# A change to a kernel

A Trainium2 kernel in raw Bass. Each change is traced through the code before it is run; then its result is given, and at the end why.

## The inputs

From the reference program:

~~~python
D_MODEL = 1024
BATCH = 1
SEQ = 512
DEPTH = 2
DEC_BATCH = 8
DEC_SEQ = 8
PAST_LEN = 1024
PAGE_SIZE = 128
N_A = DEPTH // 2
N_B = DEPTH - N_A
A_HEADS = 8
A_DK = 128
A_DV = 128
A_QK = A_HEADS * A_DK
A_VD = A_HEADS * A_DV
QKV_W = 2 * A_QK + A_VD
A_IN = QKV_W + A_VD + 2 * A_HEADS
A_CONV = 4
A_CHUNK = 64
B_HEADS = 8
B_DH = 64
B_VD = 2 * B_DH
B_QD = 2 * B_HEADS * B_DH
B_KVD = B_QD + B_HEADS * B_VD
ROPE_THETA = 10000.0
Q_BLOCK = 128
D_FF = 2816
F_CONV = 3
EPS = 1e-6
kernel_name = 'yoco_gdn_diffattn_convffn_step'
_drawn_inputs = setup_inputs
def setup_inputs(seed: int = 0) -> dict:
    key = jax.random.key(seed)
    ks = iter(jax.random.split(key, 40))
    f32 = jnp.float32
    def nrm(shape, scale):
        return jax.random.normal(next(ks), shape, f32) * scale
    def gain(shape):
        return 1.0 + nrm(shape, 0.02)
    n_pages = PAST_LEN // PAGE_SIZE
    n_used = DEC_BATCH * n_pages
    n_pool = n_used + max(n_used // 4, 1)
    page_table = jax.random.permutation(next(ks), n_pool)[:n_used].reshape(
        DEC_BATCH, n_pages).astype(jnp.int32)
    A = jax.random.uniform(next(ks), (N_A, A_HEADS), f32, 1.0, 16.0)
    dt = jnp.exp(jax.random.uniform(next(ks), (N_A, A_HEADS), f32, math.log(1e-3), math.log(1e-1)))
    return {
        'x_prompt': nrm((BATCH, SEQ, D_MODEL), 1.0),
        'x_sample': nrm((DEC_BATCH, DEC_SEQ, D_MODEL), 1.0),
        'state_delta': nrm((N_A, DEC_BATCH, A_HEADS, A_DK, A_DV), 0.1),
        'state_dconv': nrm((N_A, DEC_BATCH, A_CONV - 1, QKV_W), 1.0),
        'state_fconv': nrm((DEPTH, DEC_BATCH, F_CONV - 1, D_FF), 1.0),
        'cache_k': nrm((n_pool, PAGE_SIZE, 2 * B_HEADS, B_DH), 1.0),
        'cache_v': nrm((n_pool, PAGE_SIZE, B_HEADS, B_VD), 1.0),
        'page_table': page_table,
        'a_norm': gain((N_A, D_MODEL)),
        'a_w_in': nrm((N_A, D_MODEL, A_IN), D_MODEL ** -0.5),
        'a_conv_w': nrm((N_A, A_CONV, QKV_W), A_CONV ** -0.5),
        'a_A_log': jnp.log(A),
        'a_dt_bias': dt + jnp.log(-jnp.expm1(-dt)),
        'a_o_gain': gain((N_A, A_DV)),
        'a_w_out': nrm((N_A, A_VD, D_MODEL), A_VD ** -0.5),
        'kv_norm': gain((D_MODEL,)),
        'w_kv': nrm((D_MODEL, B_KVD), D_MODEL ** -0.5),
        'b_norm': gain((N_B, D_MODEL)),
        'b_w_q': nrm((N_B, D_MODEL, B_QD), D_MODEL ** -0.5),
        'b_lambda': nrm((N_B, 4, B_DH), 0.1),
        'b_subln': gain((N_B, B_VD)),
        'b_w_out': nrm((N_B, B_HEADS * B_VD, D_MODEL), (B_HEADS * B_VD) ** -0.5),
        'f_norm': gain((DEPTH, D_MODEL)),
        'f_w_up': nrm((DEPTH, D_MODEL, 2 * D_FF), D_MODEL ** -0.5),
        'f_conv_w': nrm((DEPTH, F_CONV, D_FF), F_CONV ** -0.5),
        'f_w_down': nrm((DEPTH, D_FF, D_MODEL), D_FF ** -0.5),
        'final_norm': gain((D_MODEL,)),
    }
def setup_inputs(seed=0):
    import zlib
    import numpy as np
    out = dict(_drawn_inputs(seed))
    spreads = {}
    factors = {'a_o_gain': 3.75, 'kv_norm': 2.85, 'b_norm': 5.566, 'b_subln': 6.295, 'final_norm': 2.79}
    for name, (base, spread) in spreads.items():
        noise = np.random.default_rng([zlib.crc32(name.encode()), seed]).standard_normal(out[name].shape)
        drawn = base * np.exp(spread * noise) if base else spread * noise
        out[name] = __import__('jax').numpy.asarray(drawn.astype(out[name].dtype))
    for name, factor in factors.items():
        out[name] = (out[name] * factor).astype(out[name].dtype)
    return out
~~~

## The kernel

This version passes the check below. Parts that the changes do not touch are left out, as marked.

~~~python
from contextlib import ExitStack
import concourse.bass as bass
from concourse import mybir
F32 = mybir.dt.float32
FR = mybir.dt.float32r
I32 = mybir.dt.int32
ALU = mybir.AluOpType
ACT = mybir.ActivationFunctionType
AX = mybir.AxisListType
P = 128
D = 1024
KB = D // P
SEQ = 512
NS = 8
TS = 8
ST = NS * TS
T = SEQ + ST
HALF = T // 2
TD = T + ST
NT = SEQ // P
H = 8
# ... lines 22 to 26 left out
FF = 2816
NF = FF // P
# ... lines 29 to 34 stand in the diff
SF = CF - 1 + TS
LA = SEQ + CA - 1 + NS * SA
LF = SEQ + CF - 1 + NS * SF
RA = NS * (CA - 1) + CA
RF = NS * (CF - 1) + CF
TA = (NS + 1) * (CA - 1)
# ... lines 41 to 47 stand in the diff
C_CAUSAL = 1424
C_NEW = 1552
# ... lines 50 to 52 left out
C_END = 2706
O_BASE = 16512
# ... lines 55 to 58 left out
O_C = O_RB + T
O_SM = O_C + 2720
O_S = O_SM + 1100
O_NT = O_S + H * P
O_W = O_NT + 2 * KB * TD
O_R = O_W + 12288
END = 53144
def yoco_step(nc, io):
# ... lines 67 to 73 left out
    with ctx:
        placed = {}
        def place(off, n, dtype):
            assert off + n <= END, (off, n)
            before = off % 8
            if (off, n, dtype) not in placed:
                placed[off, n, dtype] = nc.alloc_sbuf_tensor_at(
                    f"{'r' if dtype is FR else 'f'}{off}_{n}", [P, before + n], dtype,
                    offset=O_BASE + 4 * (off - before))
            return placed[off, n, dtype][:, before:before + n]
        pages = nc.alloc_sbuf_tensor_at("pages", [1, NS * NPG], I32, offset=O_BASE + 4 * END)
        PS = ctx.enter_context(nc.psum_tensor("PS", [P, 8, 512], F32))
        def sem(name):
            return ctx.enter_context(nc.semaphore(name))
# ... lines 88 to 98 left out
        def at(off, *shape):
            n = size(shape)
            return shaped(place(off, n, F32), shape)
        def at_r(off, *shape):
            n = size(shape)
            return shaped(place(off, n, FR), shape)
        def as_f(off, *shape):
            n = size(shape)
            return shaped(place(off, n, FR).bitcast(F32), shape)
# ... lines 108 to 112 left out
        C = at(O_C, C_END)
        ident, ones = C[:, C_ID:C_ID + P], C[:, C_ONE:C_ONE + P]
        S = at(O_S, H, P)
        sm = [O_SM]
        def small(*shape):
            v = at(sm[0], *shape)
            n = 1
            for s in shape:
                n *= s
            sm[0] += n
            assert sm[0] <= O_S
            return v
# ... lines 125 to 127 left out
        one = small(1)
# ... lines 129 to 132 left out
        sp1, sp2, sp3 = small(NT + 1, H), small(NT + 1, H), small(NT + 1, H)
        betaS, gateS = small(4), small(4)
        rt = small(NT + 1)
        lamv = at(O_R + 14000, 4, 64)
        lamt = at(O_R + 14256, 2, 64)
        lams = small(2)
        lame = small(2)
        nlam = small(1)
        rowc = small(1)
        gx16 = small(4, 16)
# ... lines 143 to 150 stand in the diff
                self.n = n
                if raw is None:
                    raw = off
                else:
                    off -= n * w
                self.raw = [at(raw + i * w, KB, cols) for i in range(n)]
                self.raw2 = [at(raw + i * w, w) for i in range(n)]
                self.hi = [at_r(off + (n + 2 * i) * w, KB, cols) for i in range(n)]
                self.lo = [at_r(off + (n + 2 * i + 1) * w, KB, cols) for i in range(n)]
                self.hi2 = [at_r(off + (n + 2 * i) * w, w) for i in range(n)]
                self.lo2 = [at_r(off + (n + 2 * i + 1) * w, w) for i in range(n)]
                self.hi_f = [as_f(off + (n + 2 * i) * w, w) for i in range(n)]
# ... lines 163 to 168 left out
        X = at(oq, NT + 1, D)
# ... lines 170 to 189 left out
        o = O_R
        actH, actH_f, actL = at_r(o, 8, T), as_f(o, 8, T), at_r(o + 8 * T, 8, T); o += 16 * T
# ... lines 192 to 196 left out
        assert o <= O_R + 15862
        rowsF = at(O_R + 15862, FF)
# ... lines 199 to 227 stand in the diff
            "ld_c", "ld_x", "ld_g", "ld_ra", "ld_sm", "ld_ab", "ld_pt"))
        ld_in = [sem(f"ld_in{n}") for n in range(2)]
# ... lines 230 to 235 left out
        ld_kp = [sem(f"ld_kp{n}") for n in range(NPG)]
        ld_vp = [sem(f"ld_vp{n}") for n in range(NPG)]
        out_s, out_k = sem("out_s"), [sem("out_k0"), sem("out_k1")]
        out_rows = sem("out_rows")
# ... lines 240 to 266 left out
        s_gx, s_vexp, s_decay = sem("s_gx"), sem("s_vexp"), sem("s_decay")
        s_out = sem("s_out")
# ... lines 269 to 278 stand in the diff
        W_IN, W_WO, W_UP, W_KV = 0, [32, 120], [40, 128], 108
        X_A, X_Z, X_F, X_KV, X_O = 0, 8, [16, 40], 24, 32
        def one_of(i, n=1):
            return slice(i * n, (i + 1) * n) if isinstance(i, int) else bass.ds(i * n, n)
        def halves(bank):
            return PS[:, bank:bank + 2, 0:HALF]
        def two(v):
            return v.rearrange("p (a b) -> p a b", a=2)
        def bc(v, n):
            return v.unsqueeze(2).to_broadcast([v.shape[0], v.shape[1], n])
        def bu(v, n):
            return v.unsqueeze(1).to_broadcast([v.shape[0], n, v.shape[1]])
        def u4(v):
            return v.rearrange("p (u c) -> p u c", u=4)
        class Chain:
            def __init__(self, eng, s):
                self.eng, self.s, self.n, self.off = eng, s, 0, 0
            def link(self, ins):
                self.n += 1
                ins.then_inc(self.s, 1)
                self.eng.wait_ge(self.s, self.off + self.n)
            def enter(self, off):
                self.off, self.at = off, self.n
            def leave(self, per, count):
                assert self.n - self.at == per, (self.n - self.at, per)
                self.n, self.off = self.at + per * count, 0
# ... lines 305 to 310 left out
        def turns(groups):
            if len(groups) == 1:
                return [(r, groups[0]) for r in range(1, ROUNDS + 1)]
            first, second = groups
# ... lines 315 to 325 left out
        def _(sp):
# ... lines 327 to 380 left out
            def ffn(l):
# ... lines 382 to 413 left out
                sp.dma_start(p_fconv[l, 0], rowsF[0:CF - 1, :]).then_inc(out_rows, 16)
                sp.dma_start(s_fconv[l].rearrange("s r c -> (s r) c"), rowsF[CF - 1:TF, :]).then_inc(out_rows, 16)
# ... lines 416 to 418 left out
            def out_kv(n):
                c = n % 2
                for t in range(NT + 1):
                    rows = P if t < NT else ST
                    m = 5 * c + t
                    if n < 2:
                        sp.wait_ge(rope_done, m + 1)
                        src, s = tok[m % 2][0:rows, :], out_k[m % 2]
                        kd, sd = p_k, s_k
                    else:
                        sp.wait_ge(v_done, m + 1)
                        src, s = (Vp[:, t, c * 512:(c + 1) * 512] if t < NT else Vn[0:ST, c * 512:(c + 1) * 512]), out_s
                        kd, sd = p_v, s_v
                    dst = (kd[0].rearrange("t h d -> t (h d)")[t * P:(t + 1) * P, c * 512:(c + 1) * 512] if t < NT
                           else sd.rearrange("s t h d -> (s t) (h d)")[:, c * 512:(c + 1) * 512])
                    sp.dma_start(dst, src).then_inc(s, 16)
# ... lines 435 to 438 left out
                    out_kv((n - 3) // 2)
            sp.wait_ge(kv_mm, 30)
# ... lines 441 to 466 stand in the diff
                sp.wait_ge(yt_evac, t + 1)
                rows = P if t < NT else ST
                dst = y_prompt[0, t * P:(t + 1) * P, :] if t < NT else y_sample.rearrange("s t d -> (s t) d")
                sp.dma_start(dst, ytok[t % 2][0:rows, :]).then_inc(out_y[t % 2], 16)
            sp.wait_ge(out_y[0], 16 * 3)
            sp.wait_ge(out_y[1], 16 * 2)
            sp.wait_ge(out_rows, 16 * 6)
# ... lines 474 to 477 left out
        def _(pe):
            def mm(out, lhsT, rhs, start=True, stop=True):
                return nc.tensor.matmul(out, lhsT, rhs, start=start, stop=stop)
            def tr(out, in_, n=P):
                return nc.tensor.transpose(out, in_, ident[0:n, 0:n])
# ... lines 483 to 486 left out
            tr(PS[:, 0, 48:50], rowsH[0:2, 0:P], 2).then_inc(ct_done, 1)
# ... lines 488 to 492 left out
            for m in range(KB):
# ... lines 494 to 498 left out
                tr(PS[:, b + 1, 0:ST], X[0:ST, NT, m * P:(m + 1) * P], ST).then_inc(xt_done, 1)
# ... lines 500 to 591 left out
            def delta(groups, it, sample):
# ... lines 593 to 599 left out
                for r, g in turns(groups):
                    G = gA if g == 0 else gB
# ... lines 602 to 760 left out
            def kv_turn(r):
                rows = P if r % 5 < NT else ST
                pe.wait_ge(rope_done, r + 1)
                if r >= 2:
                    pe.wait_ge(kt_ev, r - 1)
# ... lines 766 to 789 left out
                            kv_turn({1: 4, 2: 9, 5: 14}[n])
# ... lines 791 to 900 stand in the diff
                    pe.wait_ge(hn_ln, H + m - 1)
# ... lines 902 to 905 left out
            channels3(4, woutB, W_WO[1], oh, ol, B_WO[1])
# ... lines 907 to 919 left out
        def _(dve):
            V = nc.vector
            ch = Chain(dve, dve_ch)
            link = ch.link
            def copy(out, in_):
                return V.tensor_copy(out, in_)
            def tt(out, a, b, op):
                return V.tensor_tensor(out, a, b, op)
# ... lines 928 to 1033 left out
            def delta(groups, it, sample):
                for r, g in turns(groups):
                    if r not in R_DVE:
                        continue
                    G = gA if g == 0 else gB
# ... lines 1039 to 1232 left out
            def rope(r, m, t, c):
# ... lines 1234 to 1251 left out
                tt(tok[r % 2][0:rows, :], ra[0:rows, :], rbb[0:rows, :], ALU.add).then_inc(rope_done, 1)
            for n in range(6):
                for q in (2 * n + 2, 2 * n + 3):
                    if q < 12:
                        gain_in(q)
                if n in (0, 1, 4, 5):
# ... lines 1258 to 1351 stand in the diff
                tt(ol[:, m, :], OT[:, m, :], oh_f[:, m, :], ALU.subtract).then_inc(xl_ready, 1)
            for m in range(H):
                dve.wait_ge(hn_rb, H + m + 1)
                V.scalar_tensor_tensor(OT[:, m, :], OT[:, m, :], hgT[:, 1:2], sqo[:, m, :], ALU.mult, ALU.mult
# ... lines 1356 to 1362 left out
            for t in range(NT + 1):
# ... lines 1364 to 1367 left out
                copy(two(ytok[t % 2][0:rows, :]), PS[0:rows, 2 + 2 * (t % 2):4 + 2 * (t % 2), :]).then_inc(yt_evac, 1)
        @block.scalar
        def _(act):
            A = nc.scalar
            ch = Chain(act, act_ch)
            link = ch.link
            def f(out, in_, func, **kw):
                return A.activation(out, in_, func, **kw)
            def copy(out, in_):
                return A.activation(out, in_, ACT.Copy)
# ... lines 1378 to 1442 left out
            def delta(groups, it, sample):
                for g in groups:
                    G = gA if g == 0 else gB
# ... lines 1446 to 1456 left out
                for r, g in turns(groups):
                    if r not in R_ACT:
                        continue
                    G = gA if g == 0 else gB
# ... lines 1461 to 1561 left out
            def turned(r):
                t, c = r % 5, (r // 5) % 2
                dst = KTp if r < 10 else QT
# ... lines 1565 to 1575 stand in the diff
                    act.wait_ge(ft_done, FT - 3 + 2 * n)
# ... lines 1577 to 1580 left out
            act.wait_ge(out_rows, 16 * 4)
            for n in range(6):
# ... lines 1583 to 1587 left out
                if n in (2, 3):
                    for t in range(NT + 1):
                        rows = P if t < NT else ST
                        act.wait_ge(kv_mm, 5 * n + t + 1)
                        c = slice((n - 2) * 512, (n - 1) * 512)
                        dst = Vp[:, t, c] if t < NT else Vn[0:ST, c]
                        A.activation(dst, PS[0:rows, t, :], ACT.Copy, scale=rt[0:rows, t:t + 1]).then_inc(v_done, 1)
# ... lines 1595 to 1597 left out
                if 2 * n + 3 < 12:
# ... lines 1599 to 1661 stand in the diff
                f(sqo[:, m, :], OT[:, m, :], ACT.Square).then_inc(hn_sq, 1)
            for m in range(H):
                act.wait_ge(hn_mm, H + m + 1)
                f(two(sqo[:, m, :]), halves(2 * (m % 2)), ACT.Ln, bias=eps, scale=1.0 / P).then_inc(hn_ln, 1)
            act.wait_ge(hn_ln, 2 * H)
            for m in range(H):
                f(sqo[:, m, :], sqo[:, m, :], ACT.Exp, scale=-0.5).then_inc(hn_rb, 1)
            for m in range(H):
                act.wait_ge(hn_out, H + m + 1)
                copy(oh[:, m, :], OT[:, m, :]).then_inc(xh_ready, 1)
# ... lines 1672 to 1675 left out
        def _(pool):
            G_ = nc.gpsimd
            ch = Chain(pool, pool_ch)
            link = ch.link
            def copy(out, in_):
                return G_.tensor_copy(out, in_)
            def mul(out, a, b):
                return G_.tensor_tensor(out, a, b, ALU.mult)
            def take_wait():
                link(mul(tick, eps, eps))
# ... lines 1686 to 1725 left out
            with pool.Fori(0, NQ // 2) as i:
                ch.enter(2 * i)
                for n in range(2):
# ... lines 1729 to 1732 left out
                    dst = tailA[:, bass.ds(2 * i + n, 1), :].rearrange("p a b -> p (a b)")
# ... lines 1734 to 1740 left out
            def delta(groups, it, sample):
                cp = C_SAMPLE if sample else C_PROMPT
                M = [C[:, cp + P * n:cp + P * (n + 1)] for n in range(4)]
                for g in groups:
                    G = gA if g == 0 else gB
# ... lines 1746 to 1751 left out
                    for s, hq in ((KS, H),):
# ... lines 1753 to 1755 left out
                        else:
                            src = qkvT[:, hq + 4 * g:hq + 4 * g + 4, bass.ds(it * P, P)]
                            dst = u4(G[:, s, :])
                        copy(dst, src).then_inc(stgP[g], 1)
                    mul(u4(G[:, GX, :]), bu(M[0], 4), bc(gt, P)).then_inc(stgP[g], 1)
                for r in R_POOL:
                    for g in groups:
                        G = gA if g == 0 else gB
# ... lines 1764 to 1811 left out
            def ffn(l):
# ... lines 1813 to 1815 left out
                def refill(i, n, t):
                    pool.wait_ge(w_hi, 4 * i + (W_UP[l] + t + n + 5))
                    G_.tensor_tensor(upW.lo2[n], upW.raw2[n], upW.hi_f[n], ALU.subtract).then_inc(w_lo, 1)
                for p in range(3):
                    with pool.Fori(0, NB[p] // 2) as i:
                        ch.enter(2 * i)
                        for n in range(2):
# ... lines 1823 to 1825 left out
                            take_wait()
                            dst = tailF[:, bass.ds(2 * i + (FB[p] + n), 1), :].rearrange("p a b -> p (a b)")
# ... lines 1828 to 1836 left out
                        ch.leave(2, NB[p] // 2)
# ... lines 1838 to 1841 left out
            for n in range(12):
                if n < 2:
                    pool.wait_ge(ft_done, FT - 2 + 2 * n)
# ... lines 1845 to 1878 stand in the diff
            ffn(1)
def constants():
# ... lines 1881 to 1924 left out
        args.append(nc.dram_tensor(name, a.shape, mybir.dt.from_np(a.dtype), kind="ExternalInput").ap())
# ... lines 1926 to 1928 left out
    for n, shape in enumerate(_OUTS):
# ... lines 1930 to 1933 left out
~~~

## The check

Each version is built for the chip and then run in the instruction-level simulator with its race detector on. The run must end, and the outputs must be finite and agree with the reference within bounds. A version can fail by a data race, a semaphore race, a deadlock, NaN or inf, wrong values, a read of memory that it has not written, or a refusal by the build. The simulator fills memory that was never written with NaN and refuses most reads of bytes that still belong to an earlier tile.

## Change 1, to the kernel above

~~~diff
--- before.py
+++ after.py
@@ -29,6 +29,7 @@
 PAST = 1024
 PAGE = 128
 NPG = PAST // PAGE
+KRING = 4
 EPS = 1e-6
 LAM_INIT = 0.8 - 0.6 * 0.7408182206817179
 SA = CA - 1 + TS
@@ -41,7 +42,7 @@
 TF = (NS + 1) * (CF - 1)
 FB, NB, FT = (0, 8, 16), (8, 8, 6), 2 * NF + 3 * KB
 TB = (0, 24, 48)
-DELTA_LINKS, DELTA_ACT, DELTA_POOL, PROMPT_LINKS = 28, 8, 8, 20
+DELTA_LINKS, DELTA_ACT, DELTA_POOL = 28, 8, 8
 C_ID, C_ONE, C_PROMPT, C_SAMPLE = 0, 128, 256, 768
 C_SAME = 1280
 C_SEQ16 = 1408
@@ -143,8 +144,8 @@
         egS = small(4, 16)
         taps = [small(RA) for _ in range(2)]
         gs = [[small(12), small(12), small(8), small(8), small(4), small(4), small(4)] for _ in range(2)]
-        mx, nmx, lsum, rl = small(4, 2), small(4, 2), small(4, 2), small(4, 2)
-        dmx, dnm, dl, drl = small(2), small(1), small(2), small(2)
+        nmx, lsum, cmix = small(4, 2), small(4, 2), small(4)
+        dnm, dl, drl = small(1), small(1), small(1)
         class Slots:
             def __init__(self, off, n, cols, raw=None):
                 w = KB * cols
@@ -199,29 +200,30 @@
         kvW = Slots(O_W, 2, 256)
         o = O_R
         KTp = at(o, H, SEQ); Vp = at(o + 4096, NT, D)
-        KT = at(o, H, PAST); woutB = Slots(o, 2, P); o += 8192
-        QT = at(o, H, T); oh, oh_f = at_r(o, H, T), as_f(o, H, T); o += H * T
-        OT = at(o, H, T); ol = at_r(o, H, T)
+        woutB = Slots(o, 2, P); o += 8192
+        QT = at(o, H, T); OT = at(o, H, T); ol = at_r(o, H, T)
+        o += H * T
+        oh, oh_f = at_r(o, H, T), as_f(o, H, T)
+        Kr = at(o, KRING, D)
+        QD, QD_all = at(o + KRING * D, 2, 144), at(o + KRING * D, 288)
+        sel = at(o + KRING * D + 288, ST)
         tok = [at(o, 512), at(o + 512, 512)]
         ra, rbb = at(o + 1024, 512), at(o + 1536, 512)
         cosr, sinr = at(o + 2048, NT + 1, 64), at(o + 2368, NT + 1, 64)
         o += H * T
         KTn = at(o, H, ST); o += H * ST
         Vn = at(o, D); o += D
-        Kr = at(O_NT + 4608, NPG, D)
-        Vr = at(O_NT + 12800, NPG, D)
         o = O_NT
-        QZ = at(o, NT, 2, P); o += 1024
+        KT = at(o, H, PAST); o += H * PAST
+        Vr = at(o, NPG, D); o += NPG * D
         Pm = [at(o + n * 1024, 2, 512) for n in range(2)]; o += 2048
         Am = [at(o + n * 512, 512) for n in range(2)]; o += 1024
+        dg = [at(o + n * P, P) for n in range(2)]; o += 256
+        Pd = at(o, PAST + ST); o += PAST + ST
+        PTd = at(o, NPG + 1, P); o += (NPG + 1) * P
+        Od = at(o, 2 * P); o += 256
+        assert o <= O_R
         ATm = [at(O_S + n * 512, 512) for n in range(2)]
-        om = [at(o + n * P, P) for n in range(2)]; o += 256
-        QD = at(O_NT, 2, 144)
-        QD_all = at(O_NT, 288)
-        Pd = at(O_NT + 1152, PAST + ST)
-        PTd = at(O_NT + 2304, NPG + 1, P)
-        sel = at(O_NT + 3456, ST)
-        Od = at(O_NT + 3584, 2 * P)
         sqo = at(O_NT + 4608, H, T)
         ytok = [at(O_R + n * D, D) for n in range(2)]
         ld_c, ld_x, ld_g, ld_ra, ld_sm, ld_ab, ld_pt = (sem(n) for n in (
@@ -269,10 +271,12 @@
         kv_mm, rope_read, rope_done, v_done, kt_tr, kt_ev = (sem(n) for n in (
             "kv_mm", "rope_read", "rope_done", "v_done", "kt_tr", "kt_ev"))
         lam_v, lam_e, lam_ok = sem("lam_v"), sem("lam_e"), sem("lam_ok")
-        pq, psc, pmx, pex, pam, pat, pae, ppv, pov, pot, poe = (sem(n) for n in (
-            "pq", "psc", "pmx", "pex", "pam", "pat", "pae", "ppv", "pov", "pot", "poe"))
-        k_tr, k_evD, k_evA, d_q, d_sc, d_mx, d_ex, d_pn, d_pt, d_pe, d_pv, d_o, d_ov, d_sel = (sem(n) for n in (
-            "k_tr", "k_evD", "k_evA", "d_q", "d_sc", "d_mx", "d_ex", "d_pn", "d_pt", "d_pe", "d_pv", "d_o", "d_ov", "d_sel"))
+        psc, pmx, pex, pam, pdg, pat, pae, ppv, poe = (sem(n) for n in (
+            "psc", "pmx", "pex", "pam", "pdg", "pat", "pae", "ppv", "poe"))
+        k_tr, k_evD, k_evA, d_q, d_sc, d_mx, d_ex, d_pt, d_pe, d_pv, d_o, d_ov, d_sel = (sem(n) for n in (
+            "k_tr", "k_evD", "k_evA", "d_q", "d_sc", "d_mx", "d_ex", "d_pt", "d_pe", "d_pv", "d_o", "d_ov", "d_sel"))
+        K_BANK = (3, 7)
+        d_scores = PS.rearrange("p b n -> p (b n)")[:, 4 * 512:4 * 512 + PAST + ST]
         yt_done, yt_evac = sem("yt_done"), sem("yt_evac")
         B_IN, B_WO, B_DN = 0, [32, 48], [40, 56]
         M_WO = [32, 40]
@@ -441,26 +445,40 @@
             sp.wait_ge(kt_tr, 20)
             sp.wait_ge(out_k[0], 16 * 5)
             sp.wait_ge(out_k[1], 16 * 5)
+            sp.wait_ge(out_rows, 16 * 4)
             sp.wait_ge(ld_pt, 16)
-            def page(cache, ring, s, j, sems, n, free=None, count=None):
+            def page(cache, slot, landed, n, free=None, count=None):
                 idx = sp.value_load(pages[0:1, n], min_val=0, max_val=cache_k.shape[0] - 1)
                 if free is not None:
                     sp.wait_ge(free, count)
-                sp.dma_start(ring[:, j, :], cache[bass.ds(idx, 1)].rearrange("a p h d -> p (a h d)")
-                             ).then_inc(sems[j], 16)
+                sp.dma_start(slot, cache[bass.ds(idx, 1)].rearrange("a p h d -> p (a h d)")).then_inc(landed, 16)
+            def k_page(s, j, dyn):
+                page(cache_k, Kr[:, j % KRING], ld_kp[j], bass.ds(NPG * s + j, 1) if dyn else slice(NPG * s + j, NPG * s + j + 1),
+                     k_tr if dyn or s or j >= KRING else None, 2 * NPG * s + (2 * (j - KRING) + 2))
+            def v_page(s, j, dyn):
+                page(cache_v, Vr[:, j], ld_vp[j], bass.ds(NPG * s + j, 1) if dyn else slice(NPG * s + j, NPG * s + j + 1),
+                     d_pv if dyn or s else None, (NPG + 1) * s + (j + 1 - (NPG + 1)))
+            def pair_pages(p, more, dyn):
+                for j in range(KRING, NPG):
+                    k_page(p, j, dyn)
+                    if j % 2:
+                        for v in range(4):
+                            v_page(p, 2 * (j - 5) + v, dyn)
+                if more:
+                    for j in range(KRING):
+                        k_page(p + 1, j, dyn)
+            for j in range(KRING):
+                k_page(0, j, False)
+            for j in range(KRING, NPG):
+                k_page(0, j, False)
             for j in range(NPG):
-                page(cache_k, Kr, 0, j, ld_kp, slice(j, j + 1))
-            for j in range(NPG):
-                page(cache_v, Vr, 0, j, ld_vp, slice(j, j + 1))
-            def next_k(s, dyn):
-                for j in range(NPG):
-                    page(cache_k, Kr, s, j, ld_kp, bass.ds(NPG * s + j, 1) if dyn else slice(NPG * s + j, NPG * s + j + 1),
-                         k_tr, 2 * NPG * s + (2 * j + 2 - 2 * NPG))
-            next_k(1, False)
-            with sp.Fori(1, NS - 1) as s:
-                next_k(s + 1, True)
-            sp.wait_ge(k_tr, 2 * NPG * NS)
-            sp.wait_ge(d_sc, NS)
+                v_page(0, j, False)
+            for j in range(KRING):
+                k_page(1, j, False)
+            with sp.Fori(1, NS - 1) as p:
+                pair_pages(p, True, True)
+            pair_pages(NS - 1, False, False)
+            sp.wait_ge(ppv, 4 * H + 4)
             stream(b_w_out[0].rearrange("(k p) n -> p k n", p=P), woutB.raw, ld_wo, 4, w_lo, W_WO[1])
             ffn(1)
             for t in range(NT + 1):
@@ -791,110 +809,106 @@
             kv_turn(19)
             pe.wait_ge(kt_ev, 20)
             pe.wait_ge(v_done, 10)
-            def scores(p, qt):
-                if qt == 0:
-                    pe.wait_ge(pq, 2 * p + 3)
-                pe.wait_ge(pex, 4 * p + qt + 3)
+            def prompt_scores(p, qt):
+                n = (qt + 1) * P
+                pe.wait_ge(pex, 4 * p + (qt + 4))
                 for m in range(2):
-                    last = mm(PS[:, 2 * (qt % 2) + m, 0:(qt + 1) * P], QZ[:, qt, m, :],
-                              KTp[:, one_of(p), 0:(qt + 1) * P].rearrange("p a n -> p (a n)"))
+                    r = slice(64 * m, 64 * m + 64)
+                    mm(PS[:, m, 0:n], QT[r, one_of(p), qt * P:(qt + 1) * P].rearrange("p a n -> p (a n)"),
+                       KTp[r, one_of(p), 0:n].rearrange("p a n -> p (a n)"), True, False)
+                for m in range(2):
+                    last = mm(PS[:, m, n - P:n], ident, C[:, C_CAUSAL:C_CAUSAL + P], False, True)
                 last.then_inc(psc, 1)
             def turn_probs(p, qt):
-                pe.wait_ge(pam, 4 * p + qt + 5)
-                pe.wait_ge(pae, 4 * p + qt + 3)
+                pe.wait_ge(pam, 4 * p + (qt + 5))
+                pe.wait_ge(pdg, 4 * p + (qt + 1))
+                pe.wait_ge(pae, 4 * p + (qt + 4))
                 for kt in range(qt + 1):
-                    last = tr(PS[:, 4 + qt % 2, kt * P:(kt + 1) * P], Am[qt % 2][:, kt * P:(kt + 1) * P])
+                    last = mm(PS[:, 2, kt * P:(kt + 1) * P], Am[qt % 2][:, kt * P:(kt + 1) * P], dg[qt % 2])
                 last.then_inc(pat, 1)
             def values(p, qt):
-                pe.wait_ge(pae, 4 * p + qt + 5)
-                pe.wait_ge(poe, 4 * p + qt + 3)
+                pe.wait_ge(pae, 4 * p + (qt + 5))
+                pe.wait_ge(poe, 4 * p + (qt + 3))
                 for kt in range(qt + 1):
-                    last = mm(PS[:, 6 + qt % 2, 0:P], ATm[qt % 2][:, kt * P:(kt + 1) * P],
-                              Vp[:, kt, one_of(p, P)], kt == 0, kt == qt)
+                    last = mm(PS[:, 6, 256 + P * (qt % 2):384 + P * (qt % 2)], Vp[:, kt, one_of(p, P)],
+                              ATm[qt % 2][:, kt * P:(kt + 1) * P], kt == 0, kt == qt)
                 last.then_inc(ppv, 1)
-            def turn(p, qt):
-                pe.wait_ge(pov, 4 * p + qt + 1)
-                tr(PS[:, 6 + qt % 2, P:2 * P], om[qt % 2]).then_inc(pot, 1)
-            def head(p, more):
-                for qt in range(NT):
-                    turn_probs(p, qt)
-                    if qt:
-                        turn(p, qt - 1)
-                    if qt < 2:
-                        scores(p, qt + 2)
-                    elif more:
-                        scores(p + 1, qt - 2)
-                    values(p, qt)
-                turn(p, NT - 1)
-            scores(0, 0)
-            scores(0, 1)
-            with pe.Fori(0, H - 1) as p:
-                head(p, True)
-            head(H - 1, False)
-            pe.wait_ge(poe, 4 * H + 4)
-            def turn_pages(s, first):
-                for h in range(2 * NPG):
-                    j, n = h // 2, h // 2
+            def turn_pages(s, first, h0, n):
+                for h in range(h0, h0 + n):
+                    j = h // 2
                     if h % 2 == 0:
                         pe.wait_ge(ld_kp[j], 16 * s + 16)
-                    if not (first and n < 2):
-                        ev = k_evA if h % 2 == 0 else k_evD
-                        pe.wait_ge(ev, NPG * s + (n - 1))
+                    if not (first and h < 2):
+                        pe.wait_ge(k_evD if h % 2 else k_evA, NPG * s + j)
                     for c in range(4):
                         q = 4 * (h % 2) + c
-                        last = tr(PS[:, 3 + h % 4, c * P:(c + 1) * P], Kr[:, j, q * P:(q + 1) * P])
+                        last = tr(PS[:, K_BANK[h % 2], c * P:(c + 1) * P], Kr[:, j % KRING, q * P:(q + 1) * P])
                     last.then_inc(k_tr, 1)
-            def scores(s, between=None):
-                pe.wait_ge(d_q, s + 1)
-                pe.wait_ge(k_evA, NPG * s + NPG)
-                pe.wait_ge(k_evD, NPG * s + NPG)
-                for c in (2, 1, 0):
-                    if c == 0 and between is not None:
-                        between()
-                    n = 512 if c < 2 else ST
+            def d_scores_mm(s, parts):
+                for c in parts:
+                    if c == 2:
+                        pe.wait_ge(d_q, s + 1)
+                        pe.wait_ge(k_evA, NPG * s + NPG)
+                        pe.wait_ge(k_evD, NPG * s + NPG)
+                        mm(PS[:, 6, 0:ST], ident, C[:, C_NEW + ST * s:C_NEW + ST * (s + 1)], True, False)
                     for r in range(2):
                         for j in range(4):
                             q = 4 * r + j
                             rhs = KT[:, q, c * 512:(c + 1) * 512] if c < 2 else KTn[:, q, :]
-                            last = mm(PS[32 * j:32 * j + 32, c, 0:n], QD_all[:, 32 * q:32 * q + 32], rhs,
-                                      r == 0, r == 1)
-                last.then_inc(d_sc, 1)
-            def select(s):
-                pe.wait_ge(d_ov, s + 1)
-                for r in range(2):
-                    last = mm(PS[:, 7, 32 * r:32 * r + 32], Od[:, r * P:(r + 1) * P], sel[:, 32 * r:32 * r + 32])
-                last.then_inc(d_sel, 1)
-            def decode(s, more):
-                if more:
-                    turn_pages(s + 1, False)
-                pe.wait_ge(d_pn, s + 1)
-                pe.wait_ge(d_o, s + 1)
-                for j in range(NPG + 1):
-                    b = 7 if j < 4 else 2 if j < 8 else 1
-                    if j < NPG:
-                        last = tr(PS[:, b, (j % 4) * P:(j % 4 + 1) * P], Pd[:, j * P:(j + 1) * P])
-                    else:
-                        last = tr(PS[0:ST, b, 0:P], Pd[:, PAST:PAST + ST])
-                last.then_inc(d_pt, 1)
-                pe.wait_ge(d_pe, 2 * s + 2)
-                for j in range(NPG + 1):
+                            last = mm(PS[32 * j:32 * j + 32, 4 + c, 0:512 if c < 2 else ST],
+                                      QD_all[:, 32 * q:32 * q + 32], rhs, r == 0 and c < 2, r == 1)
+                    if c == 0:
+                        last.then_inc(d_sc, 1)
+            def d_turn_probs(s):
+                pe.wait_ge(d_ex, s + 1)
+                for j in range(NPG):
+                    tr(PS[:, 4 + j // 4, (j % 4) * P:(j % 4 + 1) * P], Pd[:, j * P:(j + 1) * P])
+                tr(PS[0:ST, 6, P:2 * P], Pd[:, PAST:PAST + ST]).then_inc(d_pt, 1)
+            def d_values(s, steps):
+                if 0 in steps:
+                    pe.wait_ge(d_pe, 2 * s + 2)
+                for j in steps:
                     k = P if j < NPG else ST
                     if j < NPG:
                         pe.wait_ge(ld_vp[j], 16 * s + 16)
                     v = (Vr[:, j, :] if j < NPG else Vn[0:ST, :]).rearrange("p (r g e) -> p r g e", r=2, g=4)
                     for g in range(4):
-                        last = mm(PS[32 * g:32 * g + 32, 0, 0:2 * P].rearrange("p (r e) -> p r e", r=2),
+                        last = mm(PS[32 * g:32 * g + 32, 4, 0:2 * P].rearrange("p (r e) -> p r e", r=2),
                                   PTd[0:k, j, 32 * g:32 * g + 32], v[:, :, g, :], j == 0, j == NPG)
                     last.then_inc(d_pv, 1)
-                if more:
-                    scores(s + 1, lambda: select(s))
-                else:
-                    select(s)
-            turn_pages(0, True)
-            scores(0)
-            with pe.Fori(0, NS - 1) as s:
-                decode(s, True)
-            decode(NS - 1, False)
+            def d_select(s):
+                pe.wait_ge(d_ov, s + 1)
+                pe.wait_ge(d_o, s + 1)
+                for r in range(2):
+                    last = mm(PS[:, 6, ST + 32 * r:ST + 32 * r + 32], Od[:, r * P:(r + 1) * P], sel[:, 32 * r:32 * r + 32])
+                last.then_inc(d_sel, 1)
+            def pair(p, s):
+                first = s is None
+                prompt_scores(p, 0)
+                turn_pages(p, first, 0, 4)
+                if not first:
+                    d_turn_probs(s)
+                for qt in range(1, NT):
+                    prompt_scores(p, qt)
+                    turn_pages(p, first, 4 * qt, 2)
+                    turn_probs(p, qt - 1)
+                    turn_pages(p, first, 4 * qt + 2, 2)
+                    values(p, qt - 1)
+                    if not first:
+                        if qt < 3:
+                            d_values(s, range(0, 4) if qt == 1 else range(4, NPG + 1))
+                        else:
+                            d_select(s)
+                d_scores_mm(p, (2, 1))
+                turn_probs(p, NT - 1)
+                d_scores_mm(p, (0,))
+                values(p, NT - 1)
+            pair(0, None)
+            for p in range(1, H):
+                pair(p, p - 1)
+            d_turn_probs(NS - 1)
+            d_values(NS - 1, range(NPG + 1))
+            d_select(NS - 1)
             for m in range(H):
                 pe.wait_ge(hn_sq, H + m + 1)
                 if m >= 2:
@@ -1258,94 +1272,74 @@
                     for t in range(NT + 1):
                         rope(5 * (n if n < 2 else n - 2) + t, 5 * n + t, t, n % 2)
             dve.wait_ge(out_rows, 16 * 4)
-            def soft(p, qt):
+            def p_max(p, qt):
+                dve.wait_ge(psc, 4 * p + (qt + 5))
+                V.tensor_reduce(nmx[:, qt, :], PS[:, 0:2, 0:(qt + 1) * P], AX.X, ALU.max, negate=True).then_inc(pmx, 1)
+            def p_mix(p, qt):
                 n = (qt + 1) * P
-                v = PS[:, 2 * (qt % 2):2 * (qt % 2) + 2, :]
-                dve.wait_ge(psc, 4 * p + qt + 5)
-                link(tt(v[:, :, n - P:n], v[:, :, n - P:n], bu(C[:, C_CAUSAL:C_CAUSAL + P], 2), ALU.add))
-                link(V.tensor_reduce(mx[:, qt, :], v[:, :, 0:n], AX.X, ALU.max))
-                V.tensor_scalar(nmx[:, qt, :], mx[:, qt, :], -0.125, None, ALU.mult).then_inc(pmx, 1)
-            def mix(p, qt):
-                n = (qt + 1) * P
-                dve.wait_ge(pex, 4 * p + qt + 5)
-                link(V.reciprocal(rl[:, qt, :], lsum[:, qt, :]))
-                link(tt(rl[:, qt, 1:2], rl[:, qt, 1:2], nlam, ALU.mult))
-                dve.wait_ge(pat, 4 * p + qt + 3)
-                link(V.tensor_scalar(Am[qt % 2][:, 0:n], Pm[qt % 2][:, 0, 0:n], rl[:, qt, 0:1], None, ALU.mult))
-                V.scalar_tensor_tensor(Am[qt % 2][:, 0:n], Pm[qt % 2][:, 1, 0:n], rl[:, qt, 1:2],
-                                       Am[qt % 2][:, 0:n], ALU.mult, ALU.add).then_inc(pam, 1)
-            def head_out(p, qt):
-                dve.wait_ge(ppv, 4 * p + qt + 5)
-                copy(om[qt % 2], PS[:, 6 + qt % 2, 0:P]).then_inc(pov, 1)
-            def head_turned(p, qt):
-                dve.wait_ge(pot, 4 * p + qt + 1)
+                dve.wait_ge(pex, 4 * p + (qt + 5))
+                link(V.tensor_scalar(cmix[:, qt:qt + 1], lsum[:, qt, 0:1], nlam, lsum[:, qt, 1:2], ALU.mult, ALU.divide))
+                dve.wait_ge(pat, 4 * p + (qt + 3))
+                V.scalar_tensor_tensor(Am[qt % 2][:, 0:n], Pm[qt % 2][:, 1, 0:n], cmix[:, qt:qt + 1],
+                                       Pm[qt % 2][:, 0, 0:n], ALU.mult, ALU.add).then_inc(pam, 1)
+            def p_out(p, qt):
+                dve.wait_ge(ppv, 4 * p + (qt + 5))
                 copy(OT[:, one_of(p), qt * P:(qt + 1) * P].rearrange("p a b -> p (a b)"),
-                     PS[:, 6 + qt % 2, P:2 * P]).then_inc(poe, 1)
-            def head(p, more):
-                for qt in range(NT):
-                    if qt < NT - 1:
-                        mix(p, qt + 1)
-                    elif more:
-                        mix(p + 1, 0)
-                    if qt:
-                        head_turned(p, qt - 1)
-                    if qt < 2:
-                        soft(p, qt + 2)
-                    elif more:
-                        soft(p + 1, qt - 2)
-                    head_out(p, qt)
-                head_turned(p, NT - 1)
-            soft(0, 0)
-            soft(0, 1)
-            mix(0, 0)
-            with dve.Fori(0, H - 1) as p:
-                ch.enter(PROMPT_LINKS * p)
-                head(p, True)
-                ch.leave(PROMPT_LINKS, H - 1)
-            head(H - 1, False)
-            def turned2(s, j):
+                     PS[:, 6, 256 + P * (qt % 2):384 + P * (qt % 2)]).then_inc(poe, 1)
+            def k_odd(s, j):
                 dve.wait_ge(k_tr, 2 * NPG * s + (2 * j + 2))
-                copy(KT[:, 4:8, j * PAGE:(j + 1) * PAGE],
-                     PS[:, 3 + (2 * j + 1) % 4, :].rearrange("p (q n) -> p q n", q=4)).then_inc(k_evD, 1)
-            def decode(s, more):
+                copy(KT[:, 4:8, j * PAGE:(j + 1) * PAGE], PS[:, K_BANK[1], :].rearrange("p (q n) -> p q n", q=4)
+                     ).then_inc(k_evD, 1)
+            def d_max(s):
                 dve.wait_ge(d_sc, s + 1)
-                link(tt(PS[:, 2, 0:ST], PS[:, 2, 0:ST],
-                        C[:, bass.ds(C_NEW + ST * s, ST)] if more else C[:, C_NEW + ST * s:C_NEW + ST * (s + 1)],
-                        ALU.add))
-                link(V.tensor_reduce(dmx[:, 0:1], PS[:, 0:2, :], AX.XY, ALU.max))
-                link(V.tensor_reduce(dmx[:, 1:2], PS[:, 2, 0:ST], AX.X, ALU.max))
-                link(tt(dmx[:, 0:1], dmx[:, 0:1], dmx[:, 1:2], ALU.max))
-                V.tensor_scalar(dnm, dmx[:, 0:1], -0.125, None, ALU.mult).then_inc(d_mx, 1)
-                if more:
-                    for j in range(3):
-                        turned2(s + 1, j)
+                V.tensor_reduce(dnm, d_scores, AX.X, ALU.max, negate=True).then_inc(d_mx, 1)
+            def d_rl(s):
                 dve.wait_ge(d_ex, s + 1)
-                link(tt(drl[:, 0:1], dl[:, 0:1], dl[:, 1:2], ALU.add))
-                link(V.reciprocal(drl[:, 0:1], drl[:, 0:1]))
-                link(tt(drl[:, 0:1], drl[:, 0:1], rowc, ALU.mult))
-                V.tensor_scalar(Pd, Pd, drl[:, 0:1], None, ALU.mult).then_inc(d_pn, 1)
-                if more:
-                    for j in range(3, NPG):
-                        turned2(s + 1, j)
+                link(V.tensor_scalar(drl, rowc, dl, None, ALU.divide))
+            def d_pe_copy(s):
                 dve.wait_ge(d_pt, s + 1)
-                copy(PTd[:, 0:4, :].rearrange("p a b -> p (a b)"), PS[:, 7, :]).then_inc(d_pe, 1)
+                copy(PTd[:, 0:4, :].rearrange("p a b -> p (a b)"), PS[:, 4, :]).then_inc(d_pe, 1)
+            def d_od(s):
                 dve.wait_ge(d_pv, (NPG + 1) * s + (NPG + 1))
-                copy(Od, PS[:, 0, 0:2 * P]).then_inc(d_ov, 1)
+                V.tensor_scalar(Od, PS[:, 4, 0:2 * P], drl, None, ALU.mult).then_inc(d_ov, 1)
+            def d_out(s):
                 dve.wait_ge(d_sel, s + 1)
-                dst = (OT[:, :, bass.ds(SEQ + TS * s, TS)] if more else OT[:, :, SEQ + TS * s:SEQ + TS * (s + 1)])
-                copy(dst, PS[:, 7, 0:ST].rearrange("p (q t) -> p q t", q=H)).then_inc(d_o, 1)
+                copy(OT[:, :, SEQ + TS * s:SEQ + TS * (s + 1)], PS[:, 6, ST:2 * ST].rearrange("p (q t) -> p q t", q=H)).then_inc(d_o, 1)
+            def pair(p, s):
+                first = s is None
+                if not first:
+                    d_max(s)
+                p_max(p, 0)
+                k_odd(p, 0)
+                k_odd(p, 1)
+                p_mix(p, 0)
+                for qt in range(1, NT):
+                    if not first and qt == 1:
+                        d_rl(s)
+                        d_pe_copy(s)
+                    if not first and qt == 3:
+                        d_od(s)
+                    p_max(p, qt)
+                    k_odd(p, 2 * qt)
+                    k_odd(p, 2 * qt + 1)
+                    p_mix(p, qt)
+                    p_out(p, qt - 1)
+                if not first:
+                    d_out(s)
+                p_out(p, NT - 1)
             dve.wait_ge(lam_ok, 1)
             rows = ident.rearrange("p (j r m t) -> p j r m t", j=4, r=2, m=2)
             for r in range(2):
                 link(tt(sel[:, 32 * r:32 * r + 32].rearrange("p (j t) -> p j t", j=4), rows[:, :, r, 0, :],
                         rows[:, :, r, 1, :], ALU.add))
-            for j in range(NPG):
-                turned2(0, j)
-            with dve.Fori(0, NS - 1) as s:
-                ch.enter(7 * s)
-                decode(s, True)
-                ch.leave(7, NS - 1)
-            decode(NS - 1, False)
+            pair(0, None)
+            for p in range(1, H):
+                pair(p, p - 1)
+            d_max(NS - 1)
+            d_rl(NS - 1)
+            d_pe_copy(NS - 1)
+            d_od(NS - 1)
+            d_out(NS - 1)
             dve.wait_ge(d_o, NS + 1)
             def o_low(m):
                 dve.wait_ge(xh_ready, X_O + m + 1)
@@ -1565,11 +1559,12 @@
                 act.wait_ge(kt_tr, r + 1)
                 src = PS[:, 5 + r % 2, :].rearrange("p (q n) -> p q n", q=4)
                 if t < NT:
-                    copy(dst[:, 4 * c:4 * c + 4, t * P:(t + 1) * P], src).then_inc(kt_ev, 1)
+                    f(dst[:, 4 * c:4 * c + 4, t * P:(t + 1) * P], src, ACT.Copy, scale=1.0 if r < 10 else 0.125
+                      ).then_inc(kt_ev, 1)
                 elif r < 10:
                     copy(KTn[:, 4 * c:4 * c + 4, :], src[:, :, 0:ST]).then_inc(kt_ev, 1)
                 else:
-                    copy(QT[:, 4 * c:4 * c + 4, SEQ:T], src[:, :, 0:ST]).then_inc(kt_ev, 1)
+                    f(QT[:, 4 * c:4 * c + 4, SEQ:T], src[:, :, 0:ST], ACT.Copy, scale=0.125).then_inc(kt_ev, 1)
             def half(n):
                 act.wait_ge(w_g, n + 1)
                 if n < 2:
@@ -1599,63 +1594,52 @@
                     act.wait_ge(kv_mm, 5 * n + 5)
                     half(2 * n + 3)
             turned(19)
-            def ex(p, qt):
+            def p_exp(p, qt):
                 n = (qt + 1) * P
-                act.wait_ge(pmx, 4 * p + qt + 1)
-                act.wait_ge(pam, 4 * p + qt + 3)
+                act.wait_ge(pmx, 4 * p + (qt + 1))
+                act.wait_ge(pam, 4 * p + (qt + 3))
                 for m in range(2):
-                    last = f(Pm[qt % 2][:, m, 0:n], PS[:, 2 * (qt % 2) + m, 0:n], ACT.Exp, bias=nmx[:, qt, m:m + 1],
-                             scale=0.125, accum_out=lsum[:, qt, m:m + 1])
+                    last = f(Pm[qt % 2][:, m, 0:n], PS[:, m, 0:n], ACT.Exp, bias=nmx[:, qt, m:m + 1],
+                             accum_out=lsum[:, qt, m:m + 1])
                 last.then_inc(pex, 1)
-            def at_(p, qt):
+            def p_turned(p, qt):
                 n = (qt + 1) * P
-                act.wait_ge(pat, 4 * p + qt + 5)
-                act.wait_ge(ppv, 4 * p + qt + 3)
-                copy(ATm[qt % 2][:, 0:n], PS[:, 4 + qt % 2, 0:n]).then_inc(pae, 1)
-            def head(p, more):
-                at_(p, 0)
-                ex(p, 2)
-                at_(p, 1)
-                ex(p, 3)
-                at_(p, 2)
-                if more:
-                    ex(p + 1, 0)
-                at_(p, 3)
-                if more:
-                    ex(p + 1, 1)
-            ex(0, 0)
-            ex(0, 1)
-            with act.Fori(0, H - 1) as p:
-                head(p, True)
-            head(H - 1, False)
-            def turned2(s, j):
+                act.wait_ge(pat, 4 * p + (qt + 5))
+                act.wait_ge(ppv, 4 * p + (qt + 3))
+                copy(ATm[qt % 2][:, 0:n], PS[:, 2, 0:n]).then_inc(pae, 1)
+            def k_even(s, j):
                 act.wait_ge(k_tr, 2 * NPG * s + (2 * j + 1))
-                copy(KT[:, 0:4, j * PAGE:(j + 1) * PAGE], PS[:, 3 + (2 * j) % 4, :].rearrange("p (q n) -> p q n", q=4)
+                copy(KT[:, 0:4, j * PAGE:(j + 1) * PAGE], PS[:, K_BANK[0], :].rearrange("p (q n) -> p q n", q=4)
                      ).then_inc(k_evA, 1)
-            act.wait_ge(ld_pt, 16)
-            def decode(s, more):
+            def d_exp(s):
                 act.wait_ge(d_mx, s + 1)
-                f(two(Pd[:, 0:PAST]), PS[:, 0:2, :], ACT.Exp, bias=dnm, scale=0.125, accum_out=dl[:, 0:1])
-                f(Pd[:, PAST:PAST + ST], PS[:, 2, 0:ST], ACT.Exp, bias=dnm, scale=0.125,
-                  accum_out=dl[:, 1:2]).then_inc(d_ex, 1)
-                if more:
-                    for j in range(NPG):
-                        turned2(s + 1, j)
+                f(Pd, d_scores, ACT.Exp, bias=dnm, accum_out=dl).then_inc(d_ex, 1)
+            def d_pe_copy(s):
                 act.wait_ge(d_pt, s + 1)
-                copy(PTd[:, 4:8, :].rearrange("p a b -> p (a b)"), PS[:, 2, :])
-                copy(PTd[0:ST, 8, :], PS[0:ST, 1, 0:P]).then_inc(d_pe, 1)
-                if more:
-                    for j in range(NPG):
-                        idx = act.value_load(pages[0:1, bass.ds(NPG * s + (NPG + j), 1)], min_val=0,
-                                             max_val=cache_v.shape[0] - 1)
-                        act.wait_ge(d_pv, (NPG + 1) * s + (j + 1))
-                        act.dma_start(Vr[:, j, :], cache_v[bass.ds(idx, 1)].rearrange("a p h d -> p (a h d)")
-                                      ).then_inc(ld_vp[j], 16)
-            for j in range(NPG):
-                turned2(0, j)
-            with act.Fori(0, NS - 1) as s:
-                decode(s, True)
-            decode(NS - 1, False)
+                copy(PTd[:, 4:8, :].rearrange("p a b -> p (a b)"), PS[:, 5, :])
+                copy(PTd[0:ST, 8, :], PS[0:ST, 6, P:2 * P]).then_inc(d_pe, 1)
+            def pair(p, s):
+                first = s is None
+                if not first:
+                    act.wait_ge(d_sc, s + 1)
+                k_even(p, 0)
+                if not first:
+                    d_exp(s)
+                p_exp(p, 0)
+                k_even(p, 1)
+                for qt in range(1, NT):
+                    if not first and qt == 1:
+                        d_pe_copy(s)
+                    k_even(p, 2 * qt)
+                    p_exp(p, qt)
+                    p_turned(p, qt - 1)
+                    k_even(p, 2 * qt + 1)
+                p_turned(p, NT - 1)
+            pair(0, None)
+            for p in range(1, H):
+                pair(p, p - 1)
+            d_exp(NS - 1)
+            d_pe_copy(NS - 1)
             first_out(1, woutB)
             act.wait_ge(d_o, NS + 1)
             for m in range(H):
@@ -1845,34 +1829,28 @@
                 low(kvW, n % 2, W_KV + n)
             pool.wait_ge(kv_mm, 30)
             pool.wait_ge(kt_ev, 20)
-            G_.memset(QZ.rearrange("p a b c -> p (a b c)"), 0.0).then_inc(pq, 1)
-            pool.wait_ge(pq, 1)
-            with pool.Fori(0, H) as p:
-                ch.enter(1 * p)
-                pool.wait_ge(psc, 4 * p + 4)
-                take_wait()
+            link(G_.memset(QD_all, 0.0))
+            def place(s):
                 for m in range(2):
                     r = slice(64 * m, 64 * m + 64)
-                    copy(QZ[r, :, m, :], QT[r, bass.ds(p, 1), 0:SEQ].rearrange("p a (t n) -> p (a t) n", n=P)
-                         ).then_inc(pq, 1)
-                ch.leave(1, H)
-            pool.wait_ge(poe, 4 * H + 4)
-            link(G_.memset(QD_all, 0.0))
-            def place(s, dyn):
-                for m in range(2):
-                    r = slice(64 * m, 64 * m + 64)
-                    src = QT[r, :, bass.ds(SEQ + TS * s, TS)] if dyn else QT[r, :, SEQ + TS * s:SEQ + TS * (s + 1)]
+                    src = QT[r, :, SEQ + TS * s:SEQ + TS * (s + 1)]
                     for v in range(2):
                         dst = QD[r, v, 0:P].rearrange("p (j x) -> p j x", j=4)[:, :, 8 * m:8 * m + 8]
                         ins = copy(dst, src[:, 4 * v:4 * v + 4, :])
                 ins.then_inc(d_q, 1)
-            place(0, False)
-            with pool.Fori(1, NS) as s:
-                ch.enter(s + (-1))
-                pool.wait_ge(d_sc, s)
+            def scales(p):
+                for qt in range(NT):
+                    pool.wait_ge(pex, 4 * p + (qt + 5))
+                    pool.wait_ge(pat, 4 * p + (qt + 3))
+                    take_wait()
+                    G_.tensor_scalar(dg[qt % 2], ident, lsum[:, qt, 0:1], None, ALU.divide).then_inc(pdg, 1)
+            place(0)
+            scales(0)
+            for p in range(1, H):
+                pool.wait_ge(d_sc, p)
                 take_wait()
-                place(s, True)
-                ch.leave(1, NS - 1)
+                place(p)
+                scales(p)
             for n in range(2):
                 low(woutB, n, W_WO[1] + n)
             out_product(1, woutB)
~~~

### Trace

1. Hunks in order.
   - KRING=4 is added. PROMPT_LINKS, mx, dmx, rl and om go. cmix and dg come, and drl shrinks to one column.
   - Layout: OT and ol alias QT at O_R+8192. oh, Kr, QD and sel share O_R+12800. KT, Vr, Pm, Am, dg, Pd, PTd and Od stack from O_NT.
   - Semaphores pq, pov, pot and d_pn go; pdg comes. K_BANK=(3,7), and d_scores covers banks 4, 5 and 6[0:64].
   - SP issues all pages. PE, DVE and ACT run pair(p, s), which interleaves prompt head p with decode s=p-1. ACT scales QT by 0.125. Pool fills QD and dg.

2. Space. From O_NT: 8192+8192+2048+1024+256+1088+1152+256 = 22208 words. O_R-O_NT = 10240+12288 = 22528, so `assert o <= O_R` holds. In the second region, sel ends at 4096+288+64 = 4448, under 4608. KTn stays at O_R+17408.

3. Does Kr land on live bytes? It covers O_R+12800..16896, which includes tok, ra, rbb, cosr, sinr and part of rowsF (from O_R+15862). SP waits kt_tr 20, out_k 80 twice and the added `sp.wait_ge(out_rows, 16 * 4)`. QD's memset follows kt_ev 20, which ACT raises after its own out_rows wait. lamv at O_R+14000 lies in Kr too, but ra already overlaid it in the passing code. Its computation is in left-out lines.

4. OT over QT. p_out(p,qt) writes head p, tile qt after ppv. PE ran prompt_scores(p,qt) earlier, and matmuls complete in order. d_out(s) writes columns SEQ+8s. place(s) read them before d_q, d_sc, d_mx and so on to d_sel. Other heads and samples are disjoint. oh overwrites Kr, QD and sel only after d_o NS+1.

5. K ring. k_page(0,4) waits k_tr 2, both halves of page 0. k_page(1,0) waits 16-8+2 = 10, page (0,4) turned. k_page(1,4) waits 18; k_page(7,7) waits 112+8 = 120. v_page(1,0) waits d_pv 1 and v_page(1,7) waits 8. A page number's semaphore has one DMA in flight, since k_tr and d_pv follow PE's wait on the previous load. Each count matches the freed slot.

6. Can SP block PE? In pair(1,0), pages 6 and 7 are issued after v(1,0..3), which need d_pv 4. PE makes those at qt=1, before it needs page 6 at qt=3. v(1,4..7) need 8, and qt=2 makes 9. The next pair's K pages then wait 26..32. No cycle. The last pair issues no further K, and the tail d_values(7) needs v(7,*), which wait for at most 9*6+9-1 = 62.

7. Credits. Old waits such as pex 4p+qt+3, with consumers at qt+5, imply four starting increments in left-out lines; d_o implies one. pmx and the new pdg start at zero and are waited at qt+1, consistently. Prompt_scores now needs the previous tile's exp (qt+4) because banks 0 and 1 are single. turn_probs needs pae qt+4 for bank 2. Both match.

8. Pair order, p=1, s=0. PE scores(1,0) waits pex 8. h=2 waits k_evA 9, given by k_even(1,0) after d_sc 1. h=3 waits k_evD 9, given by k_odd(1,0) after d_max and p_max. d_turn_probs waits d_ex 1. At qt=1, h=6 and h=7 need k_even(1,2) and k_odd(1,2), issued after the two d_pe copies, whose d_pt is posted. values(0) needs p_turned(0), whose p_exp(1) has psc. qt=2 and 3 repeat this. d_od waits d_pv 9, posted at qt=2, ahead of d_select. Pool's scales(p) finishes before turn_probs(p,3), then place(p+1) takes d_sc p+1. No cycle.

9. Reuse of small buffers. lsum is rewritten by p_exp(p+1,qt) after psc, which PE issues after turn_probs(p,3) has waited pdg 4p+4. dg waits pat qt+3, Pm waits pam, ATm waits ppv. KT is rewritten only after d_sc. dl is rewritten after d_mx(s+1), behind the linked d_rl. Od is rewritten after d_out saw d_sel. Bank 4: scores part 0 comes after d_select's d_ov wait, so d_od has read it.

10. Arithmetic. cmix = l0*nlam/l1, Am = P0+cmix*P1, and the product with dg = ident/l0 gives the normalised transpose. values with lhsT=Vp yields [e, token], OT's layout. In decode, rowc/dl scales rows of Od after the value product, which is linear. The negated maximum fits the prescaled Q. Masks enter through ident matmuls; their constants are left out, and finite values work. Two fp32 pointer scalars in one tensor_scalar are legal. The Trainium skill does not say whether divide is accepted on each engine.

11. Accumulation bits. The PSUM page says first_mm clears the bank's bits on the quadrants written. In bank 4 the d_values chain spans other work, but nothing between steps 3 and 4 starts in bank 4. The bank 6 groups (mask plus scores, values, select, turn) each run unbroken. The score chains start once per quadrant. K=64 halves go to separate banks 0 and 1.

12. Is bank 6 kept to one engine at a time? It holds scores 0:64, select 64:128, turn 128:256 and values 256:512. values(p,1) follows h=11's wait on k_odd(p,4), which sits behind p_out(p,0) in DVE order. values(p,2) likewise follows p_out(p,1).
    At qt=3 nothing does this. d_scores part 2 waits only k_evD for k_odd(p,7), while p_out(p,2) and d_out(s) come after p_mix(p,3). So PE may write columns 0:64 while DVE reads 256:384 or 64:128. values(p,3) against p_out(p,2) is also unordered. The PSUM page calls this a collision on bank and quadrant even at disjoint columns. The bytes themselves never overlap: poe qt+3 and d_o s+1 guard each column range.

13. Tail. woutB over KTp and Vp waits ppv 36, the last value product. sqo over KT and Vr follows d_o 9. ol over OT is an in-place elementwise subtract. p_out(7,3) precedes the last d_out on DVE's queue, so d_o covers it.

14. Weighing. By bytes, counts and algebra everything closes. The one open place is bank 6 at the end of each pair, where only the timing of p_mix separates the PE write from the DVE read. If the check flags by bank, B comes first. The riskiest new access by bytes is OT over QT, closed by `dve.wait_ge(ppv, 4 * p + (qt + 5))`. The forecast leans to a pass, with B as the main rival.

Verdict before the run: it passes the check (chance of passing: 66 in 100).

### Result

The version was refused by the build.

~~~text
AssertionError: tensor_scalar on nc.gpsimd: op0=divide and op1=bypass must each be one of bypass, add, subtract, mult, max, min, is_equal, is_gt, is_ge, is_le, is_lt, the Pool engine's TENSOR_SCALAR op set (neuron-cc: NCC_IXCG966 "Instruction engine check failed (Pool)"; a bit-vector op pair is a Vector-engine-only form there, NCC_IBIR766). not_equal and the bit-vector ops run on nc.vector.tensor_scalar; divide, pow, mod and abs_max on neither engine's tensor_scalar
  line 1909, in kernel: yoco_step(nc, args)
  line 1659, in yoco_step: @block.gpsimd
  line 1848, in _: scales(0)
  line 1846, in scales: G_.tensor_scalar(dg[qt % 2], ident, lsum[:, qt, 0:1], None, ALU.divide).then_inc(pdg, 1)
~~~

## Trying a fix

The build refuses op0=divide in a Pool `tensor_scalar`, reached from `scales(0)`: change 1 forms `dg` as `ident` over `lsum[:, qt, 0:1]`. Step 10 left that operation open. The message adds that divide belongs to neither engine's `tensor_scalar`, so the change's two DVE uses, for `cmix` and `drl`, are the same slip, although the message names only the Pool line. A repair has to supply 1/l0 to Pool and 1/l1 and 1/dl to DVE by an accepted operation. `V.reciprocal` stood in the passing kernel. One reciprocal in `p_mix` over both columns of `lsum` serves `cmix` and `dg`; Pool then multiplies, and must wait for `pam`, which DVE posts after the linked reciprocal, instead of `pex`.

~~~diff
--- before.py
+++ after.py
@@ -145,5 +145,5 @@
         taps = [small(RA) for _ in range(2)]
         gs = [[small(12), small(12), small(8), small(8), small(4), small(4), small(4)] for _ in range(2)]
-        nmx, lsum, cmix = small(4, 2), small(4, 2), small(4)
+        nmx, lsum, rl, cmix = small(4, 2), small(4, 2), small(4, 2), small(4)
         dnm, dl, drl = small(1), small(1), small(1)
         class Slots:
@@ -1279,5 +1279,6 @@
                 n = (qt + 1) * P
                 dve.wait_ge(pex, 4 * p + (qt + 5))
-                link(V.tensor_scalar(cmix[:, qt:qt + 1], lsum[:, qt, 0:1], nlam, lsum[:, qt, 1:2], ALU.mult, ALU.divide))
+                link(V.reciprocal(rl[:, qt, :], lsum[:, qt, :]))
+                link(V.tensor_scalar(cmix[:, qt:qt + 1], lsum[:, qt, 0:1], nlam, rl[:, qt, 1:2], ALU.mult, ALU.mult))
                 dve.wait_ge(pat, 4 * p + (qt + 3))
                 V.scalar_tensor_tensor(Am[qt % 2][:, 0:n], Pm[qt % 2][:, 1, 0:n], cmix[:, qt:qt + 1],
@@ -1296,5 +1297,6 @@
             def d_rl(s):
                 dve.wait_ge(d_ex, s + 1)
-                link(V.tensor_scalar(drl, rowc, dl, None, ALU.divide))
+                link(V.reciprocal(drl, dl))
+                link(tt(drl, drl, rowc, ALU.mult))
             def d_pe_copy(s):
                 dve.wait_ge(d_pt, s + 1)
@@ -1841,8 +1843,8 @@
             def scales(p):
                 for qt in range(NT):
-                    pool.wait_ge(pex, 4 * p + (qt + 5))
+                    pool.wait_ge(pam, 4 * p + (qt + 5))
                     pool.wait_ge(pat, 4 * p + (qt + 3))
                     take_wait()
-                    G_.tensor_scalar(dg[qt % 2], ident, lsum[:, qt, 0:1], None, ALU.divide).then_inc(pdg, 1)
+                    G_.tensor_scalar(dg[qt % 2], ident, rl[:, qt, 0:1], None, ALU.mult).then_inc(pdg, 1)
             place(0)
             scales(0)
~~~

No divide is left at a printed place. `rl` adds 8 words, still fewer than the passing kernel's softmax scalars took. The `pam` wait uses the count that `turn_probs` uses and adds no cycle, because `p_mix` never waits for Pool. `rl` is rewritten only after the next head's `psc`, behind `pdg`. The extra links lie outside counted loops. The remaining risk is what the refusal hid: bank 6 at the end of a pair, and the untested schedule. Chance of passing: 66 in 100.

The patched version failed with a data race.

~~~text
RaceCondition: Serialization hazard (Pool instruction with Q7 core 0 reading SBUF partitions 64-79 then Pool instruction with Q7 core 4 reading SBUF partitions 64-79): the earlier instruction is Pool instruction #464 and engine Pool is only synchronized with Pool instructions through #460 when the current instruction issues; two Q7 cores both reading, or both writing, the same 16 SBUF partitions at the same time can corrupt data and hang the Pool engine (seen on trn2 hardware). Make the Pool engine wait for the earlier instruction's completion before it issues the current one.
Earlier instruction:
I-14071 :  PL TensorCopy out=[dt.float32@f50604_288_180_set+18844:[[292, 64], [32, 4], [1, 8]]] in=[dt.float32@f41900_4608_176_set+297988:[[4612, 64], [576, 4], [1, 8]]]  update:S[d_q]++1
Current instruction:
[cut]
~~~

### A second try, on top of the first

The divide refusal is gone; a race it hid now shows. Pool #464 is the last copy of `place(0)`: its `d_q` increment and partition start 64 give it away. Counted from partition 64, core 0 reads 64-79. `scales(0)` follows at once, so the current instruction, cut from the message, is likely the full-height `mul` of `take_wait`, where core 4 reads 64-79. Pool is synchronized only through #460, likely the linked memset. Change 1 put `scales` straight behind `place`. The repair must make Pool wait for `place`; one `d_q` wait inside it covers every call. Step 12's bank 6 gap is also closed: `p_out(p,2)` waits for select, and the new-token scores wait for `p_out(p,2)` and `d_out(s)`.

~~~diff
--- before.py
+++ after.py
@@ -900,4 +900,7 @@
                         else:
                             d_select(s)
+                pe.wait_ge(poe, 4 * p + 7)
+                if not first:
+                    pe.wait_ge(d_o, s + 2)
                 d_scores_mm(p, (2, 1))
                 turn_probs(p, NT - 1)
@@ -1326,4 +1329,6 @@
                     k_odd(p, 2 * qt + 1)
                     p_mix(p, qt)
+                    if not first and qt == 3:
+                        dve.wait_ge(d_sel, s + 1)
                     p_out(p, qt - 1)
                 if not first:
@@ -1841,4 +1846,5 @@
                         ins = copy(dst, src[:, 4 * v:4 * v + 4, :])
                 ins.then_inc(d_q, 1)
+                pool.wait_ge(d_q, s + 1)
             def scales(p):
                 for qt in range(NT):
~~~

`d_q` rises once per `place`, so s+1 is reached by Pool's own copies. Later `place` calls already follow a linked full-height `mul`. The new waits form no cycle: `p_out(p,2)` needs select, which needs `d_od`, issued earlier on DVE; the scores need only outputs whose inputs PE has already posted. With four starting credits `p_out(p,2)` brings `poe` to 4p+7, and `d_out(s)` brings `d_o` to s+2. A further hidden race or a wrong value remains possible. Chance of passing: 70 in 100.

The patched version passed the check.

The passing run confirms both repairs the messages asked for: multiplying by a reciprocal, and the `d_q` wait. The patched version was not run on a chip. It cures the fault for the check. The bank 6 waits shared that run and answer no message, so their need is unproven; they give up overlap of `p_out(p, 2)` with select and scores. In the first forecast, "`p_mix` never waits for Pool" is false: `pat` puts it behind an earlier `pdg`. That `pdg` belongs to the tile two before, so no cycle follows.

## Why change 1 failed

On `nc.gpsimd`, `tensor_scalar` accepts only the ops that the message lists, and divide is not among them. Before the change Pool only filled, copied and multiplied at these places, and DVE took reciprocals. No order of events matters. The message also excludes divide from the Vector form, yet the traceback stops in the Pool block, whose code comes after the Vector block. What would refuse the two Vector divides, and when, was not run.

The second fault has its own rule. In a Pool compute instruction the Q7 cores are counted from the start partition of the operand. Consecutive Pool instructions are not a barrier between cores, as the Trainium skill's "GPSIMD Engine Reference" says. A half-height instruction at partition 64 and a full-height one therefore give the same partitions to different cores. Before the change every `place` was followed by `pool.wait_ge(d_sc, s)` or by the end of the loop. PE posts `d_sc` after its own wait on `d_q`, so inside the loop the copies had finished before Pool's next `take_wait`. What ordered the last `place` against the `low` after the loop is in left-out lines, and so are the allocations of `tick` and `eps`, the operands of `take_wait`'s `mul`; that this is the second instruction of the pair is inferred.

On a chip. The build refuses this version, so no program exists and nothing reaches a chip.

The trace in hindsight. Step 10 met the first fault and let it go. It left open whether divide is accepted on each engine, and step 14 then called bank 6 the one open place. The removed lines gave a warning: the old code took `V.reciprocal(rl[:, qt, :], lsum[:, qt, :])` and multiplied, while the change puts `ALU.divide` into `tensor_scalar` at three places on two engines.

Step 8 ordered `scales(p)` against `place(p+1)` by semaphores and asked nothing about the Q7 cores between `place(p)` and `scales(p)`. The half-height slice `r` in `place` was the sign to look for.

Step 12's recount holds: the `poe` wait of `values(p, 3)` reaches only `p_out(p, 1)`, so nothing orders its bank 6 write against the read in `p_out(p, 2)`. It missed that `d_select(s)` is unordered against that read as well. Step 14 still leaned to a pass over the open pair. No run showed this as a fault; the patched version orders these accesses.

To carry over. When a change gives an instruction a new ALU op or moves it to another engine, check that the op is in that engine's set for that instruction, and keep an unanswered legality question in the final weighing. The two halves in `place` touch disjoint partitions and need none between them.
